# A change to a kernel

A Trainium2 kernel in Tile. Each change is traced through the code before it is run; then its result is given, and at the end why.

## The inputs

From the reference program:

~~~python
D_MODEL = 1024
BATCH = 1
SEQ = 512
DEPTH = 1
GLA_HEADS = 4
GLA_DK = 128
GLA_DV = 256
GLA_GATE_RANK = 16
GLA_GATE_NORM = 16.0
GLA_CHUNK = 64
SWA_HEADS = 16
SWA_KV_HEADS = 4
SWA_HEAD_DIM = 64
SWA_WINDOW = 128
SWA_BLOCK = 128
ROPE_THETA = 500000.0
ROPE_DIM = SWA_HEAD_DIM // 4
PEER_HEADS = 8
PEER_NKEYS = 128
PEER_EXPERTS = PEER_NKEYS * PEER_NKEYS
PEER_QDIM = 256
PEER_TOPK = 16
PEER_TOKEN_BLOCK = 128
NORM_EPS = 1e-6
GLA_KW = GLA_HEADS * GLA_DK
GLA_VW = GLA_HEADS * GLA_DV
SWA_QW = SWA_HEADS * SWA_HEAD_DIM
SWA_KVW = SWA_KV_HEADS * SWA_HEAD_DIM
IN_SPLITS = (GLA_KW, GLA_KW, GLA_VW, GLA_VW, GLA_GATE_RANK, SWA_QW, SWA_KVW, SWA_KVW, D_MODEL, D_MODEL)
IN_WIDTH = sum(IN_SPLITS)
IN_SPLIT_POINTS = tuple(int(v) for v in np.cumsum(IN_SPLITS)[:-1])
kernel_name = 'hybrid_gla_swa_sink_peer'
_drawn_inputs = setup_inputs
def setup_inputs(seed: int = 0) -> dict:
    key = jax.random.key(seed)
    ks = jax.random.split(key, 17)
    f32 = jnp.float32
    nrm = lambda k, shape, scale: jax.random.normal(k, shape, f32) * scale
    return {
        'x': nrm(ks[0], (BATCH, SEQ, D_MODEL), 1.0),
        'norm_mix_g': 1.0 + nrm(ks[1], (DEPTH, D_MODEL), 0.02),
        'w_in': nrm(ks[2], (DEPTH, D_MODEL, IN_WIDTH), D_MODEL ** -0.5),
        'w_gk2': nrm(ks[3], (DEPTH, GLA_GATE_RANK, GLA_KW), GLA_GATE_RANK ** -0.5),
        'b_gk': nrm(ks[4], (DEPTH, GLA_KW), 0.1),
        'gla_norm_g': 1.0 + nrm(ks[5], (DEPTH, GLA_DV), 0.02),
        'q_norm_g': 1.0 + nrm(ks[6], (DEPTH, SWA_HEAD_DIM), 0.02),
        'k_norm_g': 1.0 + nrm(ks[7], (DEPTH, SWA_HEAD_DIM), 0.02),
        'attn_sinks': nrm(ks[8], (DEPTH, SWA_HEADS), 0.1),
        'w_branch_a': nrm(ks[9], (DEPTH, GLA_VW, D_MODEL), GLA_VW ** -0.5),
        'w_branch_b': nrm(ks[10], (DEPTH, SWA_QW, D_MODEL), SWA_QW ** -0.5),
        'w_out': nrm(ks[11], (DEPTH, D_MODEL, D_MODEL), D_MODEL ** -0.5),
        'norm_ffn_g': 1.0 + nrm(ks[12], (DEPTH, D_MODEL), 0.02),
        'w_peer_q': nrm(ks[13], (DEPTH, D_MODEL, PEER_HEADS * PEER_QDIM), D_MODEL ** -0.5),
        'peer_sub_keys': nrm(ks[14], (DEPTH, PEER_HEADS, 2, PEER_NKEYS, PEER_QDIM // 2), (PEER_QDIM // 2) ** -0.5),
        'peer_u': nrm(ks[15], (DEPTH, PEER_EXPERTS, D_MODEL), D_MODEL ** -0.5),
        'peer_v': nrm(ks[16], (DEPTH, PEER_EXPERTS, D_MODEL), D_MODEL ** -0.5),
    }
def setup_inputs(seed=0):
    import zlib
    import numpy as np
    out = dict(_drawn_inputs(seed))
    spreads = {}
    factors = {'norm_mix_g': 3.965,
     'b_gk': 4.169,
     'gla_norm_g': 8.0,
     'q_norm_g': 8.0,
     'k_norm_g': 8.0,
     'attn_sinks': 8.0,
     'norm_ffn_g': 8.0,
     'w_peer_q': 3.943,
     'peer_sub_keys': 3.952,
     'peer_u': 4.374,
     'peer_v': 3.92}
    for name, (base, spread) in spreads.items():
        noise = np.random.default_rng([zlib.crc32(name.encode()), seed]).standard_normal(out[name].shape)
        drawn = base * np.exp(spread * noise) if base else spread * noise
        out[name] = __import__('jax').numpy.asarray(drawn.astype(out[name].dtype))
    for name, factor in factors.items():
        out[name] = (out[name] * factor).astype(out[name].dtype)
    return out
~~~

## The kernel

This version passes the check below. Parts that the changes do not touch are left out, as marked.

~~~python
from contextlib import ExitStack
import numpy as np
import concourse.bass as bass
import concourse.tile as tile
from concourse import mybir
from concourse._compat import with_exitstack
F32 = mybir.dt.float32
F32R = mybir.dt.float32r
BF = mybir.dt.bfloat16
I32 = mybir.dt.int32
U32 = mybir.dt.uint32
AF = mybir.ActivationFunctionType
OP = mybir.AluOpType
AX = mybir.AxisListType
PSUM = bass.MemoryType.PSUM
DRAM = bass.MemoryType.DRAM
D = 1024
T = 512
NT = 4
KB = 8
EPS = 1e-6
NEG = -1e30
SM = dict(gmix=(0, 8), gffn=(8, 16), glag=(16, 18), bgk=(18, 22), qg=(22, 86), kg=(86, 150),
          sink=(150, 166), cos=(166, 198), sin=(198, 230))
NSM = 230
WB = (2, 3)
NGA = 5
NXU = 3
RS = 14
DS = (4, 6, 8, 11, 13, 15, 18, 23)
LO = ((0, 2, 16, 0), (2, 2, 8, 32), (4, 4, 4, 48), (8, 8, 1, 64))
GH = [[f"gk{h}", f"gq{h}", f"gv{h}", f"gv{h}"] for h in range(4)]
UNITS = (["skv"] * 4 + ["glr"] + ["sq"] * 8 + ["gr"] * 8 + ["gb"] * 8
         + GH[0] + GH[1] + ["wb"] * WB[0] + GH[2] + ["wb"] * (WB[1] - WB[0]) + GH[3] + ["wb"] * (8 - WB[1])
         + ["ga"] * NGA + ["wa", "ga"] * (8 - NGA) + ["wa"] * NGA + ["wo"] * 8 + ["wpq"] * 16)
NB = 128
N0 = 33
NOO = 6
AHEAD = 5
LEAD = 17
TAIL = 1
GL = 2
GS = 1
TG = 128
TD = T - TG
NCK = TD // 32
DENSE = [("U", b) for b in range(N0)]
for _b in range(NB):
    DENSE.append(("V", _b))
    if _b + N0 < NB:
        DENSE.append(("U", _b + N0))
@with_exitstack
def tile_block(ctx, tc, xT, wst, smalls, wgk2, keysT, uT, vv, u_rows, v_rows, out):
    nc = tc.nc
    ctx.enter_context(tc.manual_schedule())
    P = ctx.enter_context(tc.tile_pool(name="keep", bufs=1, side="left"))
    PS = ctx.enter_context(tc.tile_pool(name="psum", bufs=1, space=PSUM))
    sF = ctx.enter_context(ExitStack())
    F = sF.enter_context(tc.tile_pool(name="front", bufs=1, side="right"))
    xt = F.tile([128, KB, T], F32, name="xt", tag="gr")
    sm = P.tile([128, NSM], F32, name="sm")
    nc.sync.dma_start(sm, smalls)
    def S(n):
        return sm[:, SM[n][0]:SM[n][1]]
    ones = F.tile([128, 128], F32, name="ones")
    nc.vector.memset(ones, 1.0)
    eps = P.tile([128, 1], F32, name="eps")
    nc.vector.memset(eps, EPS)
    jp = F.tile([128, 128], I32, name="jp")
    nc.gpsimd.iota(jp, pattern=[[1, 128]], base=0, channel_multiplier=-1)
    ident = P.tile([128, 128], F32, name="ident")
    nc.vector.tensor_scalar(ident, jp, 0.0, None, op0=OP.is_equal)
    class Stream:
        def __init__(self, nraw, nsp, ahead):
            self.src, self.raw, self.sp = [], {}, {}
            self.nraw, self.nsp, self.ahead = nraw, nsp, ahead
            self.nd = self.ns = 0
            self.lo_eng = lambda u: nc.gpsimd
            self.defer, self.goal = False, 0
        def dmas(self, n):
            while self.nd < min(n, len(self.src)):
                r = P.tile([128, 1024], F32, name=f"raw{self.nd}", tag="raw", bufs=self.nraw)
                nc.sync.dma_start(r, self.src[self.nd])
                self.raw[self.nd] = r
                self.nd += 1
        def splits(self, n):
            while self.ns < min(n, len(self.src)):
                u = self.ns
                self.dmas(u + 1)
                r = self.raw.pop(u)
                hi = P.tile([128, 1024], F32R, name=f"whi{u}", tag="whi", bufs=self.nsp)
                lo = P.tile([128, 1024], F32R, name=f"wlo{u}", tag="wlo", bufs=self.nsp)
                nc.scalar.copy(hi, r)
                self.lo_eng(u).tensor_tensor(lo, r, hi.bitcast(F32), OP.subtract)
                self.sp[u] = (hi, lo)
                self.ns += 1
        def get(self, u):
            self.dmas(u + self.nraw + 1)
            self.goal = u + 1 + self.ahead
            self.splits(u + 1 if self.defer else self.goal)
            self.dmas(u + self.nraw + 1)
            return self.sp.pop(u)
    st = Stream(3, 3, 2)
# ... lines 104 to 106 left out
        for kind, b in DENSE:
# ... lines 108 to 112 left out
    pos = [0]
    def unit(name):
        assert UNITS[pos[0]] == name, (UNITS[pos[0]], name, pos[0])
        pos[0] += 1
        return st.get(pos[0] - 1)
    mi, nm = [0], [4]
    def mbank(shape=None, dt=F32):
        mi[0] += 1
        return PS.tile(shape or [128, 512], dt, name=f"mm{mi[0]}", tag=f"M{mi[0] % nm[0]}")
    ones_acc = {}
    def split(hi_ap, lo_ap, src, lo_eng=None, hi_eng=None):
        (hi_eng or nc.scalar.copy)(hi_ap, src)
        (lo_eng or nc.gpsimd).tensor_tensor(lo_ap, src, hi_ap.bitcast(F32), OP.subtract)
    def proj(w, act, n=T, c0=0, bank=None, each=None):
        whi, wlo = w
        ahi, alo = act
        ps = bank if bank is not None else mbank()
        whi = whi.rearrange("p (k c) -> p k c", k=KB)
        wlo = wlo.rearrange("p (k c) -> p k c", k=KB)
        for kb in range(KB):
            for i, (a, b) in enumerate(((whi, ahi), (whi, alo), (wlo, ahi))):
                nc.tensor.matmul(ps[:, :n], a[:, kb, :], b[:, kb, c0:c0 + n],
                                 start=(kb == 0 and i == 0), stop=(kb == KB - 1 and i == 2))
            if each is not None:
                each()
        return ps
# ... lines 139 to 151 left out
    def tables(n):
        nc.scalar.preload_act_table_set(n)
    def newton(r, src, sc, m):
        nc.vector.tensor_scalar(m, src, sc, EPS, OP.mult, OP.add)
        nc.vector.tensor_tensor(m, m, r, OP.mult)
        nc.vector.tensor_tensor(m, m, r, OP.mult)
        nc.vector.tensor_scalar(m, m, -0.5, 1.5, OP.mult, OP.add)
        nc.vector.tensor_tensor(r, r, m, OP.mult)
    LNEXP = "natural_log_exp_and_others"
    hhi = P.tile([128, KB, T], F32R, name="hhi", tag="hhi")
    hlo = P.tile([128, KB, T], F32R, name="hlo", tag="hlo")
    sW = ctx.enter_context(ExitStack())
    W = sW.enter_context(tc.tile_pool(name="swa", bufs=1, side="left"))
    Bt = F.tile([128, 4, T], F32, name="Bt", tag="Bt")
    tables(LNEXP)
    st.lo_eng = lambda u: nc.vector if u < 2 else nc.gpsimd
# ... lines 168 to 174 left out
    rb = F.tile([128, T], F32, name="rb", tag="rb")
    rt = F.tile([128, 2, NT], F32, name="rt")
    def x_norm():
        for kb in range(KB):
            s = W.tile([128, T], F32, name="xsq", tag="t2", bufs=6)
# ... lines 180 to 187 left out
        ssq = PS.tile([128, 512], F32, name="ssq", tag="O")
        sst = PS.tile([128, 512], F32, name="sst", tag="PT")
# ... lines 190 to 197 left out
    H = (hhi, hlo)
    mcur = W.tile([128, 128], U32, name="mcur")
    nc.vector.tensor_scalar(mcur, jp, 0.0, None, op0=OP.is_le)
    mprev = W.tile([128, 128], U32, name="mprev")
    nc.vector.tensor_scalar(mprev, jp, 0.0, None, op0=OP.is_gt)
    fcur = W.tile([128, 128], F32, name="fcur")
    nc.vector.tensor_scalar(fcur, jp, 0.0, None, op0=OP.is_ge)
    fprev = W.tile([128, 128], F32, name="fprev")
    nc.vector.tensor_scalar(fprev, jp, 0.0, None, op0=OP.is_lt)
    mbd = F.tile([128, 128], U32, name="mbd")
    nc.vector.tensor_scalar(mbd, jp, 0.0, None, op0=OP.is_ge)
    nc.vector.memset(mbd[0:64, 64:128], 0)
    qg8 = W.tile([128, 64], F32, name="qg8")
    nc.vector.tensor_scalar(qg8, S("qg"), 0.125, None, op0=OP.mult)
    nsink = W.tile([128, 16], F32, name="nsink")
# ... lines 213 to 215 left out
    sq = F.tile([128, NT, 1024], F32, name="sqraw", tag="gb")
    sk = W.tile([128, NT, 256], F32, name="skraw")
    sv = W.tile([128, NT, 256], F32, name="sv")
    qT = F.tile([128, KB, T], F32, name="qT", tag="A16")
    kT = W.tile([128, 2, T], F32, name="kT")
    def heads_norm(raw, nt, t, g):
        nh = 8 // nt
        s = W.tile([128, T], F32, name="hsq", tag="t2", bufs=6)
# ... lines 224 to 226 left out
        ss = W.tile([128, 8], F32, name="hss", tag="hss", bufs=4)
        nc.vector.tensor_reduce(ss, s.rearrange("p (h d) -> p h d", d=64), AX.X, OP.add)
        s1 = W.tile([128, 2, 8], F32, name="hsr", tag="hsr", bufs=4)
# ... lines 230 to 238 left out
        tm = [W.tile([128, nt, nh, 8], F32, name=f"rp{i}", tag="rp", bufs=8) for i in range(4)]
# ... lines 240 to 245 left out
    def transpose_to(dst, srcs, tag):
        p = PS.tile([128, 512], F32, name="tp", tag=tag)
        for i, s in enumerate(srcs):
            nc.tensor.transpose(p[:, i * 128:(i + 1) * 128], s, ident)
        nc.scalar.copy(dst, p[:, :len(srcs) * 128].rearrange("p (a b) -> p a b", b=128))
    def q_prep(c):
        def tr(t):
            transpose_to(qT[:, 4 * c:4 * c + 4, t * 128:(t + 1) * 128],
                         [sq[:, t, (4 * c + i) * 128:(4 * c + i + 1) * 128] for i in range(4)], "PT" if t % 2 else "O")
        for t in range(NT + 2):
            if t < NT:
                heads_norm(sq[:, t:t + 1, c * 512:(c + 1) * 512], 1, t, qg8)
            if t >= 2:
                tr(t - 2)
            yield QP
    QP = 6
    def k_prep():
        def tr(t):
            transpose_to(kT[:, :, t * 128:(t + 1) * 128],
                         [sk[:, t, i * 128:(i + 1) * 128] for i in range(2)], "PT" if t % 2 else "O")
# ... lines 266 to 275 left out
    obh = F.tile([128, KB, T], F32R, name="obh", tag="obh")
    obl = F.tile([128, KB, T], F32R, name="obl", tag="obl")
    def fillers():
        while fill:
            fill.pop(0)()
        st.splits(st.goal)
        st.dmas(st.goal + st.nraw - st.ahead)
    def swa():
        st_ = {}
        def a(i):
            t, kvb, hf = i // 4, (i // 2) % 2, i % 2
            sp = PS.tile([128, 2, 2, 256], F32, name="sp", tag="S2")
# ... lines 288 to 297 left out
            m = W.tile([128, 4, 128], F32, name="sm_", tag="t2", bufs=6)
# ... lines 299 to 307 left out
            stt = W.tile([128, 5, 4], F32, name="stt", tag="stt", bufs=4)
# ... lines 309 to 312 left out
            p = W.tile([128, 4, 128], F32, name="p_", tag="t2", bufs=6)
# ... lines 314 to 320 left out
        def b(i):
            t = i // 4
            p = st_[i]
            pt = PS.tile([128, 4, 128], F32, name="pt", tag="PT")
            for j in range(4):
                nc.tensor.transpose(pt[:, j], p[:, j], ident)
            pc = W.tile([128, 4, 128], F32, name="pc", tag="pc", bufs=2)
            nc.vector.tensor_tensor(pc, pt, fcur[:, None, :].to_broadcast([128, 4, 128]), OP.mult)
            pp = None
            if t:
                pp = W.tile([128, 4, 128], F32, name="pp", tag="pp", bufs=2)
                nc.vector.tensor_tensor(pp, pt, fprev[:, None, :].to_broadcast([128, 4, 128]), OP.mult)
            st_[i] = (pc, pp)
        def c(i):
            t, kvb, hf = i // 4, (i // 2) % 2, i % 2
            pc, pp = st_.pop(i)
            o = PS.tile([128, 2, 128], F32, name="o_", tag="M3" if i % 2 else "O")
# ... lines 338 to 346 left out
        def d(i, o):
            t, kvb, hf = i // 4, (i // 2) % 2, i % 2
            bs = slice(kvb * 4 + hf * 2, kvb * 4 + hf * 2 + 2)
            ts = slice(t * 128, t * 128 + 128)
            split(obh[:, bs, ts], obl[:, bs, ts], o, lo_eng=nc.vector)
# ... lines 352 to 366 left out
    side = []
    def step(n=1):
        for _ in range(n):
            while side:
                try:
                    next(side[0])
                    break
                except StopIteration:
                    side.pop(0)
    def flush():
        while side:
            step()
    wait = [0]
    def tick():
        wait[0] -= 1
        while wait[0] <= 0 and side:
            try:
                wait[0] += next(side[0]) or 4
            except StopIteration:
                side.pop(0)
        wait[0] = max(wait[0], 0)
    side.append(x_norm())
    def evac(dst, src, t, dve=None):
        if t % 2 if dve is None else dve:
            nc.vector.tensor_scalar(dst, src, rt[:, 0, t:t + 1], None, op0=OP.mult)
        else:
            nc.scalar.activation(dst, src, AF.Copy, scale=rt[:, 0, t:t + 1])
# ... lines 394 to 403 left out
    glr = W.tile([16, T], F32, name="glr")
    nc.scalar.copy(glr, ps[0:16, :])
    nc.vector.tensor_tensor(glr, glr, rb[0:16, :], OP.mult)
    wg2 = W.tile([16, T], F32, name="wg2")
    nc.sync.dma_start(wg2, wgk2)
    zm = W.tile([128, T], F32, name="zm")
    nc.gpsimd.memset(zm, 1.0)
    nc.gpsimd.memset(zm.rearrange("p (c s) -> p c s", s=64)[:, :, 0:1], 0.0)
    def decay():
        for h in range(4):
            z = PS.tile([128, T], F32, name="z", tag="PT" if h % 2 else "O")
            nc.tensor.matmul(z, wg2[:, h * 128:(h + 1) * 128], glr, start=True, stop=True)
            az = W.tile([128, T], F32, name="az", tag="t2", bufs=6)
# ... lines 417 to 419 left out
            mz = W.tile([128, T], F32, name="mz", tag="t2", bufs=6)
# ... lines 421 to 433 left out
    gr = F.tile([128, KB, T], F32, name="gr", tag="gr")
    NR = 4
    late, fill = [], []
    def gr_act(d):
        fill.append(lambda: nc.scalar.activation(gb[:, d], gr[:, d], AF.Tanh, scale=0.5))
        late.append(d)
    def gr_late():
        while fill:
            fill.pop(0)()
        while late:
            d = late.pop(0)
            nc.vector.scalar_tensor_tensor(gr[:, d], gb[:, d], 1.0, gr[:, d], OP.add, OP.mult)
    for d in range(8):
        w = unit("gr")
        if d == NR:
            flush()
            gb = F.tile([128, KB, T], F32, name="gb", tag="gb")
# ... lines 451 to 471 left out
    G = sG.enter_context(tc.tile_pool(name="gla", bufs=1, side="right"))
    oT = F.tile([128, 8, T], F32, name="oT", tag="A16")
    am = []
    for i in range(2):
        a_ = G.tile([128, NT, 128], F32, name=f"am{i}")
# ... lines 477 to 479 left out
    def rr_step(n=1):
        for _ in range(n):
            if side:
                g = side.pop(0)
                try:
                    next(g)
                    side.append(g)
                except StopIteration:
                    pass
    def mid():
        n = [0]
        def f():
            n[0] += 1
            if n[0] == 4:
                rr_step(1)
        return f
    def gla_units(h):
        for n in ("gk", "gq"):
            w = unit(f"{n}{h}")
            ps = proj(w, H)
            t_ = G.tile([128, T], F32, name=f"{n}{h}", tag=n, bufs=2)
# ... lines 501 to 504 left out
        v = G.tile([128, NT, 256], F32, name=f"v{h}", tag="v", bufs=2)
# ... lines 506 to 513 left out
    SC = 128 ** -0.5
    def gla(h):
        B = Bt[:, h]
# ... lines 517 to 519 left out
        qt = G.tile([128, T], F32, name="qt", tag="qt", bufs=1)
        kt = G.tile([128, T], F32, name="kt", tag="kt", bufs=1)
        tmp = lambda: G.tile([128, T], F32, name="gt", tag="gt", bufs=3)
# ... lines 523 to 534 left out
        dd = G.tile([128, 8], F32, name="dd", tag="dd", bufs=2)
        nc.scalar.copy(dd, c8(e3)[:, :, 63])
        nc.vector.scalar_tensor_tensor(q, q, SC, e3, OP.mult, OP.mult)
        e4 = tmp()
        nc.scalar.activation(e4, d4, AF.Exp, scale=1.0 / 16)
        nc.gpsimd.tensor_tensor(k, k, e4, OP.mult)
        dt = G.tile([128, NT], F32, name="dt", tag="dt", bufs=2)
# ... lines 542 to 544 left out
        a = PS.tile([128, 2, NT, 128], F32, name="att", tag="S2")
# ... lines 546 to 551 left out
        A = am[h % 2]
# ... lines 553 to 559 left out
        kp = PS.tile([128, 3, 128], F32, name="kp", tag="PT")
        for t in range(3):
            nc.tensor.transpose(kp[:, t], k[:, t * 128:t * 128 + 128], ident)
        ke = G.tile([128, 3, 128], F32, name="ke", tag="ke", bufs=1)
        nc.scalar.copy(ke, kp)
        yield
        s = PS.tile([128, 4, 256], F32, name="st", tag="S2")
# ... lines 567 to 569 left out
        for t in range(3):
            n = G.tile([128, 256], F32, name="state", tag="state", bufs=3)
# ... lines 572 to 577 left out
        for eb in range(2):
            es = slice(eb * 128, eb * 128 + 128)
            o = PS.tile([128, T], F32, name="og", tag="PT" if eb else "O")
# ... lines 581 to 588 left out
        for eb in range(2):
            s_ = G.tile([128, T], F32, name="gsq", tag="gt", bufs=3)
# ... lines 591 to 594 left out
        ss = PS.tile([128, T], F32, name="gss", tag="PT" if h % 2 else "O")
        nc.tensor.matmul(ss, ones, sqs[0], start=True, stop=True)
        tables(LNEXP)
        r = G.tile([128, T], F32, name="grr", tag="gr_", bufs=1)
        nc.scalar.activation(r, ss, AF.Ln, bias=eps, scale=1.0 / 256)
        nc.scalar.activation(r, r, AF.Exp, scale=-0.5)
        newton(r, ss, 1.0 / 256, G.tile([128, T], F32, name="gl", tag="gt", bufs=3))
# ... lines 602 to 605 left out
    def wb_units(ds):
        for d in ds:
            w = unit("wb")
            ps = proj(w, (obh, obl), each=mid())
            nc.vector.scalar_tensor_tensor(gb[:, d], gb[:, d], 1.0, ps, OP.add, OP.mult)
            yield
# ... lines 612 to 630 left out
    gat = F.tile([128, 4, T], F32, name="gat", tag="Bt")
    def ga_unit(d):
        w = unit("ga")
        ps = proj(w, H, each=mid())
        gas[d] = gat[:, d] if d < 4 else gr[:, d - 4]
        nc.vector.tensor_tensor(gas[d], ps, rb, OP.mult)
    def ga_act(d):
        nc.scalar.activation(gas[d], gas[d], AF.Tanh, scale=0.5)
    oah = F.tile([128, KB, T], F32R, name="oah", tag="obh")
    oal = F.tile([128, KB, T], F32R, name="oal", tag="obl")
    def oa_split(d):
        nc.vector.scalar_tensor_tensor(oT[:, d], gr[:, d], 0.5, oT[:, d], OP.mult, OP.mult)
        split(oah[:, d], oal[:, d], oT[:, d], lo_eng=(nc.vector if d % 2 else nc.gpsimd))
# ... lines 644 to 656 left out
    M = sM.enter_context(tc.tile_pool(name="merge", bufs=1, side="right"))
    mh = P.tile([128, KB, T], F32R, name="mh", tag="hhi")
    ml = P.tile([128, KB, T], F32R, name="ml", tag="hlo")
    mrs = {}
    def wa_unit(d):
        w = unit("wa")
        ps = proj(w, (oah, oal))
        r = M.tile([128, T], F32, name="mr", tag="mr", bufs=8)
        nc.vector.scalar_tensor_tensor(r, gas.pop(d), 1.0, ps, OP.add, OP.mult)
        nc.vector.tensor_tensor(r, r, gb[:, d], OP.add)
        mrs[d] = r
# ... lines 668 to 676 left out
    x2 = F.tile([128, KB, T], F32, name="xt2", tag="gr")
    nc.sync.dma_start(x2, xT)
    sM.close()
    bt4 = F.tile([128, 4, T], F32, name="bt4", tag="Bt")
    x1 = F.tile([128, KB, T], F32, name="x1T", tag="A16")
    XP = ctx.enter_context(tc.tile_pool(name="xtok", bufs=1, side="left"))
    DR = ctx.enter_context(tc.tile_pool(name="scratch", bufs=1, space=DRAM))
    ssq = PS.tile([128, 512], F32, name="ssq2", tag="S2")
    xtok = XP.tile([128, D], F32, name="xtok")
    x1s = DR.tile([128, NT, D], F32, name="x1s")
    x1t = F.tile([128, NT, D], F32, name="x1t", tag="gb")
    sR = ctx.enter_context(ExitStack())
    RA = sR.enter_context(tc.tile_pool(name="work", bufs=1, side="left"))
    def slot(dt=F32, name="oo", n=1024):
        return RA.tile([128, n], dt, name=name, tag="oo", bufs=NOO)
# ... lines 692 to 695 left out
    xuh = F.tile([128, KB, T], F32R, name="xuh", tag="obh")
    xul = F.tile([128, KB, T], F32R, name="xul", tag="obl")
    def x1_tail(d):
        if d >= 6:
            nc.tensor.matmul(ssq, ones, sqs.pop(d), start=(d == 6), stop=(d == 7))
        p = PS.tile([128, NT, 128], F32, name="tp", tag="PT" if d % 2 else "O")
        for t in range(NT):
            nc.tensor.transpose(p[:, t], x1[:, d, t * 128:(t + 1) * 128], ident)
        return p
# ... lines 705 to 721 left out
    xh = P.tile([128, KB, T], F32R, name="xh", tag="hhi")
    xl = P.tile([128, KB, T], F32R, name="xl", tag="hlo")
    tables(LNEXP)
    rb = F.tile([128, T], F32, name="rb2", tag="rb")
# ... lines 726 to 730 left out
    xn0 = XP.tile([128, KB, TG], F32, name="xn0", tag="xn0")
    XN, XU = (xh, xl), (xuh, xul)
    qpt = [xtok[:, i * T:(i + 1) * T] for i in range(2)]
    hr, qps = {}, {}
    def xn_hi(kb):
        h = bt4[:, kb % 4]
        nc.vector.scalar_tensor_tensor(h, x1[:, kb], S("gffn")[:, kb:kb + 1], rb, OP.mult, OP.mult)
        nc.scalar.copy(xh[:, kb], h)
        hr[kb] = h
    def xn_lo(kb):
        eng = nc.vector if kb in (1, 3, 6) else nc.gpsimd
        eng.tensor_tensor(xl[:, kb], hr[kb], xh[:, kb].bitcast(F32), OP.subtract)
        nc.scalar.copy(xn0[:, kb], hr.pop(kb)[:, 0:TG])
    def xtok_fill(hf):
        p = PS.tile([128, 512], F32, name="tp", tag="PT" if hf else "O")
        for i in range(4):
            nc.tensor.transpose(p[:, i * 128:(i + 1) * 128], xn0[:, hf * 4 + i], ident)
        nc.scalar.copy(xtok[:, hf * 512:(hf + 1) * 512], p)
    vt, it, w1, w2 = slot(name="vals"), slot(U32, "idx"), slot(name="w1"), slot(name="w2")
    vals, idx = [[x[:, i * 512:(i + 1) * 512].rearrange("p (t h k) -> p t h k", t=NT, h=8) for i in range(2)] for x in (vt, it)]
# ... lines 751 to 753 left out
    posu = w2[:, 0:512].bitcast(U32).rearrange("p (t h k) -> p t h k", t=NT, h=8)
    def top16(jobs):
        for v, ix, src, tmp in jobs:
            nc.vector.max(v[:, 0:8], src)
        for v, ix, src, tmp in jobs:
            nc.vector.max_index(ix[:, 0:8], v[:, 0:8], src)
        for v, ix, src, tmp in jobs:
            nc.vector.match_replace(tmp, v[:, 0:8], src, NEG)
        for v, ix, src, tmp in jobs:
            nc.vector.max(v[:, 8:16], tmp)
        for v, ix, src, tmp in jobs:
            nc.vector.max_index(ix[:, 8:16], v[:, 8:16], tmp)
    def scores(hp):
        qp = qps.pop(hp)
        sc = PS.tile([128, NT, 128], F32, name="sc", tag="PT" if hp % 2 else "O")
        for t in range(NT):
            nc.tensor.matmul(sc[:, t], qp[:, t * 128:(t + 1) * 128], ky[hp // 8][:, hp % 8, :], start=True, stop=True)
        va, ix, hh = vals[hp // 8], idx[hp // 8], hp % 8
# ... lines 772 to 780 left out
    def cands(h):
        top16([(best[:, t, h], posu[:, t, h], cdt[h % 2][:, t], c2t[t]) for t in range(NT)])
    for hp in range(17):
        if hp < 16:
# ... lines 785 to 790 left out
            else:
                nc.scalar.copy(qpt[hp % 2], ps)
            qps[hp] = qpt[hp % 2]
            if hp == 0:
# ... lines 795 to 798 left out
        if hp == NXU - 1:
            sF.close()
            Dn = ctx.enter_context(tc.tile_pool(name="dense", bufs=1, side="right"))
            R = sR.enter_context(tc.tile_pool(name="route", bufs=1, side="left"))
            gate = R.tile([128, NT, 8, 16], F32, name="gate")
            best = gate
            idf = R.tile([128, NT, 16, 16], BF, name="idf")
            idd = R.tile([128, NT, 8, 16], BF, name="idd")
            iof = R.tile([128, 128], F32, name="iof")
            nc.gpsimd.iota(iof, pattern=[[1, 128]], base=0, channel_multiplier=0, allow_small_or_imprecise_dtypes=True)
            qb = Dn.tile([128, 4096], F32, name="qb", tag="gbuf", bufs=2)
            qpt = [qb[:, i * T:(i + 1) * T] for i in range(2)]
        if hp in (5, 6):
            xtok_fill(hp - 5)
        if hp == 7:
            c16 = XP.tile([128, 16, 128], BF, name="c16", tag="xn0")
            clo = XP.tile([128, 16, 128], BF, name="clo")
            for c_, steps in ((c16, ((0, 16, 1, 0),)), (clo, LO)):
                for a0, na, st_, b0 in steps:
                    nc.gpsimd.iota(c_[:, a0:a0 + na], pattern=[[st_, na], [0, 128]], base=b0, channel_multiplier=0,
                                   allow_small_or_imprecise_dtypes=True)
        if hp:
            scores(hp - 1)
        if hp % 2 and hp >= 3:
            cands((hp - 3) // 2)
    cands(7)
    gd = DR.tile([NCK, 128, 4096], F32, name="gd")
    eidx = XP.tile([128, 128], I32, name="eidx")
    wgt = XP.tile([128, 128], F32, name="wgt")
    def tree(dst, m):
        for n in (1, 2, 4):
            nc.vector.tensor_tensor(m[:, 0::2 * n], m[:, 0::2 * n], m[:, n::2 * n], OP.add)
            if n < 4:
                yield
        nc.vector.tensor_tensor(dst, m[:, 0], m[:, 8], OP.add)
    pb = R.tile([128, 2, NT, 128], BF, name="pb")
    pbf = pb.rearrange("p s t x -> p s (t x)")
    def positions():
        pf = posu.rearrange("p t h k -> p (t h k)")
        sl = [slot(dt, "pt_") for dt in (F32, F32, U32)]
        i3, i1, q, q2, m = sl[0][:, 0:512], sl[0][:, 512:], sl[1][:, 0:512], sl[1][:, 512:], sl[2][:, 0:512]
        nc.vector.tensor_scalar(i3, pf, 64.0, 0.75, OP.is_ge, OP.mult)
        nc.vector.tensor_scalar(i1, pf, 32.0, None, OP.is_ge)
        nc.vector.scalar_tensor_tensor(q, pf, 48.0, i3, OP.is_ge, OP.add)
        nc.vector.scalar_tensor_tensor(q2, q, 0.5, i1, OP.mult, OP.add)
        nc.vector.tensor_scalar(m, q2, -8.0, 15.0, OP.mult, OP.add)
        nc.vector.tensor_tensor(m, m, pf, OP.bitwise_and)
        nc.vector.tensor_copy(pbf[:, 1], m)
    def eq_mult(t, sd):
        eq = R.tile([128, 16, 128], BF, name="eq", tag="eq", bufs=1)
        nc.vector.tensor_tensor(eq, pb[:, sd, t, None, :].to_broadcast([128, 16, 128]), c16 if sd else clo,
                                OP.is_equal if sd else OP.is_ge)
        e4 = eq.rearrange("p a (h k) -> p a h k", k=16)
        ix = (idf[:, t, 1:16:2, :] if sd else idd[:, t]).rearrange("p h a -> p a h")
        nc.vector.tensor_tensor(e4, e4, ix[:, :, :, None].to_broadcast([128, 16, 8, 16]), OP.mult)
        return eq
    def decode(t):
        ij = R.tile([128, 2, 128], F32, name="ij", tag="ij", bufs=2)
        for sd in range(2):
            eq = eq_mult(t, sd)
            yield
            yield from tree(ij[:, sd], eq)
        gf = gate[:, t].rearrange("p h k -> p (h k)")
        if t == 0:
            nc.vector.scalar_tensor_tensor(eidx, ij[:, 0], 128.0, ij[:, 1], OP.mult, OP.add)
            nc.vector.tensor_copy(wgt, gf)
            return
        yield
        p = PS.tile([128, 3, 128], F32, name="ijp", tag="PT")
        for i, s_ in enumerate((ij[:, 0], ij[:, 1], gf)):
            nc.tensor.transpose(p[:, i], s_, ident)
        ijg = R.tile([128, 3, 128], F32, name="ijg", tag="ijg", bufs=2)
        nc.scalar.copy(ijg, p)
        ijgs[t] = ijg
    ijgs, hot, gbs = {}, {}, {}
    def onehot(n):
        t, t0 = n // 32 + 1, (n % 32) * 4
        ijg = ijgs[t]
        o = slot(F32, "oh").rearrange("p (s k x) -> p s k x", s=2, k=4)
        for k in range(4):
            c = [ijg[:, r, t0 + k:t0 + k + 1] for r in range(3)]
            nc.vector.tensor_scalar(o[:, 0, k], iof, c[1], None, op0=OP.is_equal)
            nc.vector.tensor_scalar(o[:, 1, k], iof, c[0], c[2], OP.is_equal, OP.mult)
        hot[n] = o
    def gmm(n):
        c, q = n // 8, n % 8
        if q == 0:
            gbs[c] = Dn.tile([128, 128, 32], F32, name="gbuild", tag="gbuf", bufs=2)
        o = hot.pop(n)
        p = PS.tile([128, 4, 128], F32, name="gp", tag=("M2", "M3", "O")[n % 3])
        for k in range(4):
            nc.tensor.matmul(p[:, k], o[:, 0, k], o[:, 1, k], start=True, stop=True)
        nc.scalar.copy(gbs[c].rearrange("p i t -> p t i")[:, q * 4:q * 4 + 4, :], p)
        if q == 7:
            g = gbs.pop(c).rearrange("p i t -> p (i t)")
            for x0, x1_ in ((0, 256), (256, 4096)) if c == NCK - 1 else ((0, 4096),):
                nc.scalar.dma_start(gd[c, :, x0:x1_], g[:, x0:x1_])
    def route():
        b32 = gate.rearrange("p t h k -> p (t h) k")
        for i in range(2):
            nc.scalar.copy(idf[:, :, 8 * i:8 * i + 8], idx[i])
        id0 = idf[:, :, 0:16:2, :]
        nc.scalar.copy(idd[:, :, :, 0], id0[:, :, :, 0])
        nc.vector.tensor_tensor(idd[:, :, :, 1:16], id0[:, :, :, 1:16], id0[:, :, :, 0:15], OP.subtract)
        nc.vector.tensor_copy(pbf[:, 0], posu.rearrange("p t h k -> p (t h k)"))
        positions()
        mx = R.tile([128, 32], F32, name="gmax")
        nc.vector.tensor_copy(mx, b32[:, :, 0])
        nc.vector.tensor_tensor(b32, b32, mx[:, :, None].to_broadcast([128, 32, 16]), OP.subtract)
        nc.scalar.activation(b32, b32, AF.Exp)
        yield
        d1 = decode(1)
        for _ in range(7):
            next(d1)
        ss = R.tile([128, 32], F32, name="gsum")
        nc.vector.tensor_reduce(ss, b32, AX.X, OP.add)
        nc.vector.reciprocal(ss, ss)
        nc.vector.tensor_tensor(b32, b32, ss[:, :, None].to_broadcast([128, 32, 16]), OP.mult)
        yield
        next(d1, None)
        n = 32 * (NT - 1)
        for i in range(AHEAD):
            onehot(i)
        yield
        dec = None
        for i in range(n):
            if i % 32 == DS[0]:
                dec = decode((i // 32 + 2) % NT)
            if dec is not None and i % 32 in DS:
                next(dec, None)
            if i + AHEAD < n:
                onehot(i + AHEAD)
            gmm(i)
            yield
    def gather():
        hd = XP.tile([128, 128], F32, name="hd")
        acc = Lt.tile([128, D], F32, name="acc")
        def issue(rows, g):
            b_ = Dn.tile([128, 4, D], F32, name="rows", tag="gbuf", bufs=2)
            for i in range(4):
                nc.gpsimd.indirect_dma_start(
                    out=b_[:, i], out_offset=None, in_=rows,
                    in_offset=bass.IndirectOffsetOnAxis(ap=eidx[:, 4 * g + i:4 * g + i + 1], axis=0))
            return b_
        todo = [(u_rows, g) for g in range(32)] + [(v_rows, g) for g in range(32)]
        nxt = issue(*todo[0])
        yield
        for n, (rows, g) in enumerate(todo):
# ... lines 947 to 951 left out
            if n == 32:
                nc.scalar.activation(hd, hd, AF.Gelu)
                nc.vector.tensor_tensor(wgt, wgt, hd, OP.mult)
            for i in range(4):
                s_ = 4 * g + i
                if n < 32:
                    nc.vector.scalar_tensor_tensor(cur[:, i], cur[:, i], 1.0, xtok, OP.mult, OP.mult,
                                                   accum_out=hd[:, s_:s_ + 1])
                else:
                    nc.vector.scalar_tensor_tensor(acc, cur[:, i], wgt[:, s_:s_ + 1], acc, OP.mult, OP.add)
                yield
        nc.sync.dma_start(out[0:128, :], acc)
    ring, gts, ws, accs = {}, {}, {}, []
    def get():
        pos[0] += 1
        return st.get(pos[0] - 1)
    def h_step(b, each=None):
        w = get()
        bank = PS.tile([128, 512], F32, name="hp", tag=f"M{b % 2}")
        ps = proj(w, XN, n=TD, c0=TG, bank=bank, each=each)
        g = Dn.tile([128, TD], F32, name="ring", tag="ring", bufs=N0 + 1)
        nc.scalar.activation(g, ps[:, :TD], AF.Gelu)
        ring[b] = g
    def g_load(q):
        g = Lt.tile([128, NCK, 128], F32, name="gt", tag="gt", bufs=2)
        nc.sync.dma_start(g, gd[:, :, q * 128:(q + 1) * 128].rearrange("c j x -> j c x"))
        gts[q] = g
    def w_step(b):
        if b % 4 == 0 and b // 4 + 1 < NB // 4:
            g_load(b // 4 + 1)
        g = gts[b // 4].rearrange("p c (i t) -> p c i t", t=32)[:, :, b % 4, :]
        wr = Lt.tile([128, TD], F32, name="wr", tag="wr", bufs=1)
        nc.vector.tensor_tensor(wr.rearrange("p (c t) -> p c t", t=32),
                                ring.pop(b).rearrange("p (c t) -> p c t", t=32), g, OP.mult)
        hi = Lt.tile([128, TD], F32R, name="wh", tag="wh", bufs=2)
        lo = Lt.tile([128, TD], F32R, name="wl", tag="wl", bufs=2)
        nc.scalar.copy(hi, wr)
        nc.vector.tensor_tensor(lo, wr, hi.bitcast(F32), OP.subtract)
        ws[b] = (hi, lo)
    def v_step(b):
        vh_, vl_ = get()
        hi, lo = ws.pop(b)
        for t in range(TD // 128):
            ts = slice(t * 128, t * 128 + 128)
            for i, (a, v_) in enumerate(((hi, vh_), (lo, vh_), (hi, vl_))):
                for hf in range(2):
                    nc.tensor.matmul(accs[2 * t + hf], a[:, ts], v_[:, hf * 512:(hf + 1) * 512],
                                     start=(b == 0 and i == 0), stop=(b == NB - 1 and i == 2))
    base = len(UNITS)
    st.lo_eng = lambda u: (nc.vector if LEAD - 2 <= u - base <= N0 + 2 else nc.gpsimd if u < base or DENSE[u - base][0] == "U" or (DENSE[u - base][1] > NB - N0 and u % 2) else nc.vector)
    r_ = route()
    per = 32 * (NT - 1) / (N0 - LEAD - TAIL) / KB
    due = [0.0]
    def feed():
        due[0] += per
        while due[0] >= 1:
            due[0] -= 1
            next(r_, None)
    for b in range(N0):
        h_step(b, feed if LEAD <= b < N0 - TAIL else None)
        if b in (RS, RS + 1, LEAD - 1):
            next(r_)
        if b == N0 - TAIL - 1:
# ... lines 1015 to 1017 left out
            Lt = ctx.enter_context(tc.tile_pool(name="late", bufs=1, side="right"))
            side.append(gather())
        if b == N0 - GL:
            g_load(0)
        if b == N0 - GS:
            step()
    big = PS.tile([128, 2, 512], F32, name="oacc", tag="S2")
    accs += [big[:, 0], big[:, 1]] + [PS.tile([128, 512], F32, name="oa_", tag=tg) for tg in ("PT", "O", "M2", "M3")]
    w_step(0)
    gacc = 0.0
    for b in range(NB):
        if b + 1 < NB:
            w_step(b + 1)
        v_step(b)
        if b == NB - 8:
            flush()
            xr = Dn.tile([128, 4, D], F32, name="xr", tag="gbuf", bufs=2)
            nc.sync.dma_start(xr[:, 0:NT - 1], x1s[:, 1:NT])
        if b + N0 < NB:
            h_step(b + N0)
        gacc += 2.4 if b + N0 < NB else 1.0
        while gacc >= 1:
            gacc -= 1
            step()
    flush()
    for t in range(TD // 128):
        for hf in range(2):
            c = slice(hf * 512, (hf + 1) * 512)
            nc.vector.tensor_tensor(xr[:, t, c], xr[:, t, c], accs[2 * t + hf], OP.add)
            nc.sync.dma_start(out[(t + 1) * 128:(t + 2) * 128, c], xr[:, t, c])
def layout(inputs):
    f = np.float32
    A = {k: np.asarray(v) for k, v in inputs.items()}
# ... lines 1051 to 1053 left out
    gq, gk, gv, gr, _, sq, sk, sv, ga, gb = [win[:, o[j]:o[j + 1]] for j in range(10)]
# ... lines 1055 to 1059 left out
    sq = sq[:, cols]
    def ws(w):
        n = w.shape[1] // 128
        return w.reshape(8, 128, n, 128).transpose(2, 1, 0, 3).reshape(n, 128, 1024)
    def tm(w, kk):
        n = w.shape[1]
        return w.reshape(8 // kk, kk, 128, n).transpose(0, 2, 1, 3).reshape(8 // kk, 128, kk * n)
# ... lines 1067 to 1087 left out
    U, V = A["peer_u"][0], A["peer_v"][0]
    C = np.ascontiguousarray
# ... lines 1090 to 1100 left out
def kernel(**inputs):
# ... lines 1102 to 1105 left out
    for name, a in layout(inputs).items():
        arrays[f"in_{name}_dram"] = a
        args.append(nc.dram_tensor(f"in_{name}_dram", a.shape, mybir.dt.from_np(a.dtype), kind="ExternalInput").ap())
    args.append(nc.dram_tensor("out_0_dram", (T, D), F32, kind="ExternalOutput").ap())
# ... lines 1110 to 1114 left out
~~~

## The check

Each version is built for the chip and then run in the instruction-level simulator with its race detector on. The run must end, and the outputs must be finite and agree with the reference within bounds. A version can fail by a data race, a semaphore race, a deadlock, NaN or inf, wrong values, a read of memory that it has not written, or a refusal by the build. The simulator fills memory that was never written with NaN and refuses most reads of bytes that still belong to an earlier tile. Tile gives a tile its slot at its first write; tiles of one tag take their slots in the order in which the code first writes them, while other ready work may be reordered; a deadlock over slots is found when the kernel is built.

## Change 1, to the kernel above

~~~diff
--- before.py
+++ after.py
@@ -26,7 +26,7 @@
 WB = (2, 3)
 NGA = 5
 NXU = 3
-RS = 14
+RS = (4, 6, 7)
 DS = (4, 6, 8, 11, 13, 15, 18, 23)
 LO = ((0, 2, 16, 0), (2, 2, 8, 32), (4, 4, 4, 48), (8, 8, 1, 64))
 GH = [[f"gk{h}", f"gq{h}", f"gv{h}", f"gv{h}"] for h in range(4)]
@@ -34,21 +34,33 @@
          + GH[0] + GH[1] + ["wb"] * WB[0] + GH[2] + ["wb"] * (WB[1] - WB[0]) + GH[3] + ["wb"] * (8 - WB[1])
          + ["ga"] * NGA + ["wa", "ga"] * (8 - NGA) + ["wa"] * NGA + ["wo"] * 8 + ["wpq"] * 16)
 NB = 128
-N0 = 33
+N0 = 48
+NRING = 32
 NOO = 6
 AHEAD = 5
-LEAD = 17
-TAIL = 1
+LEAD = 11
+TAIL = 3
 GL = 2
 GS = 1
+WA = 2
 TG = 128
 TD = T - TG
 NCK = TD // 32
-DENSE = [("U", b) for b in range(N0)]
-for _b in range(NB):
-    DENSE.append(("V", _b))
-    if _b + N0 < NB:
-        DENSE.append(("U", _b + N0))
+def dense_order():
+    seq = [("U", b) for b in range(N0)]
+    occ, nu = NRING, N0
+    for b in range(NB):
+        if b == 0:
+            occ -= WA
+        if b + WA < NB and not NRING <= b + WA < N0:
+            occ -= 1
+        seq.append(("V", b))
+        if nu < NB and occ < NRING:
+            seq.append(("U", nu))
+            nu += 1
+            occ += 1
+    return seq
+DENSE = dense_order()
 @with_exitstack
 def tile_block(ctx, tc, xT, wst, smalls, wgk2, keysT, uT, vv, u_rows, v_rows, out):
     nc = tc.nc
@@ -802,8 +814,8 @@
             R = sR.enter_context(tc.tile_pool(name="route", bufs=1, side="left"))
             gate = R.tile([128, NT, 8, 16], F32, name="gate")
             best = gate
-            idf = R.tile([128, NT, 16, 16], BF, name="idf")
-            idd = R.tile([128, NT, 8, 16], BF, name="idd")
+            idf = R.tile([128, NT, 2, 16, 8], BF, name="idf")
+            idd = R.tile([128, NT, 16, 8], BF, name="idd")
             iof = R.tile([128, 128], F32, name="iof")
             nc.gpsimd.iota(iof, pattern=[[1, 128]], base=0, channel_multiplier=0, allow_small_or_imprecise_dtypes=True)
             qb = Dn.tile([128, 4096], F32, name="qb", tag="gbuf", bufs=2)
@@ -822,7 +834,8 @@
         if hp % 2 and hp >= 3:
             cands((hp - 3) // 2)
     cands(7)
-    gd = DR.tile([NCK, 128, 4096], F32, name="gd")
+    gd = DR.tile([NB // 4, 128, NCK, 128], F32, name="gd")
+    hs = DR.tile([N0 - NRING, 128, TD], F32, name="hs")
     eidx = XP.tile([128, 128], I32, name="eidx")
     wgt = XP.tile([128, 128], F32, name="wgt")
     def tree(dst, m):
@@ -833,6 +846,8 @@
         nc.vector.tensor_tensor(dst, m[:, 0], m[:, 8], OP.add)
     pb = R.tile([128, 2, NT, 128], BF, name="pb")
     pbf = pb.rearrange("p s t x -> p s (t x)")
+    def kh(v):
+        return v.rearrange("p (t k h) -> p t k h", t=NT, h=8)
     def positions():
         pf = posu.rearrange("p t h k -> p (t h k)")
         sl = [slot(dt, "pt_") for dt in (F32, F32, U32)]
@@ -843,14 +858,14 @@
         nc.vector.scalar_tensor_tensor(q2, q, 0.5, i1, OP.mult, OP.add)
         nc.vector.tensor_scalar(m, q2, -8.0, 15.0, OP.mult, OP.add)
         nc.vector.tensor_tensor(m, m, pf, OP.bitwise_and)
-        nc.vector.tensor_copy(pbf[:, 1], m)
+        nc.vector.tensor_copy(kh(pbf[:, 1]), m.rearrange("p (t h k) -> p t k h", t=NT, h=8))
     def eq_mult(t, sd):
         eq = R.tile([128, 16, 128], BF, name="eq", tag="eq", bufs=1)
         nc.vector.tensor_tensor(eq, pb[:, sd, t, None, :].to_broadcast([128, 16, 128]), c16 if sd else clo,
                                 OP.is_equal if sd else OP.is_ge)
-        e4 = eq.rearrange("p a (h k) -> p a h k", k=16)
-        ix = (idf[:, t, 1:16:2, :] if sd else idd[:, t]).rearrange("p h a -> p a h")
-        nc.vector.tensor_tensor(e4, e4, ix[:, :, :, None].to_broadcast([128, 16, 8, 16]), OP.mult)
+        e4 = eq.rearrange("p a (k h) -> p a k h", h=8)
+        ix = idf[:, t, 1] if sd else idd[:, t]
+        nc.vector.tensor_tensor(e4, e4, ix[:, :, None, :].to_broadcast([128, 16, 16, 8]), OP.mult)
         return eq
     def decode(t):
         ij = R.tile([128, 2, 128], F32, name="ij", tag="ij", bufs=2)
@@ -858,14 +873,16 @@
             eq = eq_mult(t, sd)
             yield
             yield from tree(ij[:, sd], eq)
-        gf = gate[:, t].rearrange("p h k -> p (h k)")
+        gf = gate[:, t].rearrange("p h k -> p k h")
         if t == 0:
             nc.vector.scalar_tensor_tensor(eidx, ij[:, 0], 128.0, ij[:, 1], OP.mult, OP.add)
-            nc.vector.tensor_copy(wgt, gf)
+            nc.vector.tensor_copy(wgt.rearrange("p (k h) -> p k h", h=8), gf)
             return
         yield
+        gk = R.tile([128, 128], F32, name="gkh", tag="gkh")
+        nc.vector.tensor_copy(gk.rearrange("p (k h) -> p k h", h=8), gf)
         p = PS.tile([128, 3, 128], F32, name="ijp", tag="PT")
-        for i, s_ in enumerate((ij[:, 0], ij[:, 1], gf)):
+        for i, s_ in enumerate((ij[:, 0], ij[:, 1], gk)):
             nc.tensor.transpose(p[:, i], s_, ident)
         ijg = R.tile([128, 3, 128], F32, name="ijg", tag="ijg", bufs=2)
         nc.scalar.copy(ijg, p)
@@ -875,10 +892,11 @@
         t, t0 = n // 32 + 1, (n % 32) * 4
         ijg = ijgs[t]
         o = slot(F32, "oh").rearrange("p (s k x) -> p s k x", s=2, k=4)
+        nc.vector.tensor_tensor(o[:, 0], iof[:, None, :].to_broadcast([128, 4, 128]),
+                                ijg[:, 1, t0:t0 + 4][:, :, None].to_broadcast([128, 4, 128]), OP.is_equal)
         for k in range(4):
-            c = [ijg[:, r, t0 + k:t0 + k + 1] for r in range(3)]
-            nc.vector.tensor_scalar(o[:, 0, k], iof, c[1], None, op0=OP.is_equal)
-            nc.vector.tensor_scalar(o[:, 1, k], iof, c[0], c[2], OP.is_equal, OP.mult)
+            nc.vector.tensor_scalar(o[:, 1, k], iof, ijg[:, 0, t0 + k:t0 + k + 1], ijg[:, 2, t0 + k:t0 + k + 1],
+                                    OP.is_equal, OP.mult)
         hot[n] = o
     def gmm(n):
         c, q = n // 8, n % 8
@@ -890,17 +908,18 @@
             nc.tensor.matmul(p[:, k], o[:, 0, k], o[:, 1, k], start=True, stop=True)
         nc.scalar.copy(gbs[c].rearrange("p i t -> p t i")[:, q * 4:q * 4 + 4, :], p)
         if q == 7:
-            g = gbs.pop(c).rearrange("p i t -> p (i t)")
-            for x0, x1_ in ((0, 256), (256, 4096)) if c == NCK - 1 else ((0, 4096),):
-                nc.scalar.dma_start(gd[c, :, x0:x1_], g[:, x0:x1_])
+            g = gbs.pop(c).rearrange("p (q i) t -> p q (i t)", i=4)
+            for x0, x1_ in ((0, 2), (2, 32)) if c == NCK - 1 else ((0, 32),):
+                nc.scalar.dma_start(gd[x0:x1_, :, c].rearrange("q j x -> j q x"), g[:, x0:x1_])
     def route():
         b32 = gate.rearrange("p t h k -> p (t h) k")
         for i in range(2):
-            nc.scalar.copy(idf[:, :, 8 * i:8 * i + 8], idx[i])
-        id0 = idf[:, :, 0:16:2, :]
-        nc.scalar.copy(idd[:, :, :, 0], id0[:, :, :, 0])
-        nc.vector.tensor_tensor(idd[:, :, :, 1:16], id0[:, :, :, 1:16], id0[:, :, :, 0:15], OP.subtract)
-        nc.vector.tensor_copy(pbf[:, 0], posu.rearrange("p t h k -> p (t h k)"))
+            for sd in range(2):
+                nc.scalar.copy(idf[:, :, sd, :, 4 * i:4 * i + 4], idx[i][:, :, sd::2, :].rearrange("p t h a -> p t a h"))
+        nc.scalar.copy(idd[:, :, 0], idf[:, :, 0, 0])
+        nc.vector.tensor_tensor(idd[:, :, 1:16], idf[:, :, 0, 1:16], idf[:, :, 0, 0:15], OP.subtract)
+        yield
+        nc.vector.tensor_copy(kh(pbf[:, 0]), posu.rearrange("p t h k -> p t k h"))
         positions()
         mx = R.tile([128, 32], F32, name="gmax")
         nc.vector.tensor_copy(mx, b32[:, :, 0])
@@ -961,35 +980,52 @@
                     nc.vector.scalar_tensor_tensor(acc, cur[:, i], wgt[:, s_:s_ + 1], acc, OP.mult, OP.add)
                 yield
         nc.sync.dma_start(out[0:128, :], acc)
-    ring, gts, ws, accs = {}, {}, {}, []
-    def get():
+    ring, gts, wrs, ws, accs = {}, {}, {}, {}, []
+    def get(kind, b):
+        assert DENSE[pos[0] - base] == (kind, b)
         pos[0] += 1
         return st.get(pos[0] - 1)
     def h_step(b, each=None):
-        w = get()
+        w = get("U", b)
         bank = PS.tile([128, 512], F32, name="hp", tag=f"M{b % 2}")
         ps = proj(w, XN, n=TD, c0=TG, bank=bank, each=each)
-        g = Dn.tile([128, TD], F32, name="ring", tag="ring", bufs=N0 + 1)
+        if NRING <= b < N0:
+            g = Dn.tile([128, TD], F32, name="hw", tag="hw", bufs=2)
+        else:
+            g = Dn.tile([128, TD], F32, name="ring", tag="ring", bufs=NRING)
+            ring[b] = g
         nc.scalar.activation(g, ps[:, :TD], AF.Gelu)
-        ring[b] = g
+        if NRING <= b < N0:
+            nc.scalar.dma_start(hs[b - NRING], g)
+    def h_load(b):
+        if NRING <= b < N0:
+            ring[b] = Lt.tile([128, TD], F32, name="hr", tag="hr", bufs=3)
+            nc.sync.dma_start(ring[b], hs[b - NRING])
     def g_load(q):
         g = Lt.tile([128, NCK, 128], F32, name="gt", tag="gt", bufs=2)
-        nc.sync.dma_start(g, gd[:, :, q * 128:(q + 1) * 128].rearrange("c j x -> j c x"))
+        nc.sync.dma_start(g, gd[q])
         gts[q] = g
-    def w_step(b):
+    def w_a(b):
+        if b >= NB:
+            return
         if b % 4 == 0 and b // 4 + 1 < NB // 4:
             g_load(b // 4 + 1)
         g = gts[b // 4].rearrange("p c (i t) -> p c i t", t=32)[:, :, b % 4, :]
-        wr = Lt.tile([128, TD], F32, name="wr", tag="wr", bufs=1)
+        wr = Lt.tile([128, TD], F32, name="wr", tag="wr", bufs=2)
         nc.vector.tensor_tensor(wr.rearrange("p (c t) -> p c t", t=32),
                                 ring.pop(b).rearrange("p (c t) -> p c t", t=32), g, OP.mult)
-        hi = Lt.tile([128, TD], F32R, name="wh", tag="wh", bufs=2)
-        lo = Lt.tile([128, TD], F32R, name="wl", tag="wl", bufs=2)
+        hi = Lt.tile([128, TD], F32R, name="wh", tag="wh", bufs=3)
         nc.scalar.copy(hi, wr)
+        wrs[b] = (wr, hi)
+    def w_b(b):
+        if b >= NB:
+            return
+        wr, hi = wrs.pop(b)
+        lo = Lt.tile([128, TD], F32R, name="wl", tag="wl", bufs=3)
         nc.vector.tensor_tensor(lo, wr, hi.bitcast(F32), OP.subtract)
         ws[b] = (hi, lo)
     def v_step(b):
-        vh_, vl_ = get()
+        vh_, vl_ = get("V", b)
         hi, lo = ws.pop(b)
         for t in range(TD // 128):
             ts = slice(t * 128, t * 128 + 128)
@@ -998,7 +1034,7 @@
                     nc.tensor.matmul(accs[2 * t + hf], a[:, ts], v_[:, hf * 512:(hf + 1) * 512],
                                      start=(b == 0 and i == 0), stop=(b == NB - 1 and i == 2))
     base = len(UNITS)
-    st.lo_eng = lambda u: (nc.vector if LEAD - 2 <= u - base <= N0 + 2 else nc.gpsimd if u < base or DENSE[u - base][0] == "U" or (DENSE[u - base][1] > NB - N0 and u % 2) else nc.vector)
+    st.lo_eng = lambda u: (nc.gpsimd if u - base < RS[1] else nc.vector)
     r_ = route()
     per = 32 * (NT - 1) / (N0 - LEAD - TAIL) / KB
     due = [0.0]
@@ -1009,7 +1045,7 @@
             next(r_, None)
     for b in range(N0):
         h_step(b, feed if LEAD <= b < N0 - TAIL else None)
-        if b in (RS, RS + 1, LEAD - 1):
+        if b in RS or b == LEAD - 1:
             next(r_)
         if b == N0 - TAIL - 1:
             for _ in r_:
@@ -1023,22 +1059,32 @@
             step()
     big = PS.tile([128, 2, 512], F32, name="oacc", tag="S2")
     accs += [big[:, 0], big[:, 1]] + [PS.tile([128, 512], F32, name="oa_", tag=tg) for tg in ("PT", "O", "M2", "M3")]
-    w_step(0)
-    gacc = 0.0
-    for b in range(NB):
-        if b + 1 < NB:
-            w_step(b + 1)
+    for b in range(WA):
+        w_a(b)
+        w_b(b)
+    gacc, todo = 0.0, list(DENSE[N0:])
+    def work(g):
+        nonlocal gacc
+        gacc += g
+        while gacc >= 1:
+            gacc -= 1
+            step()
+    for n, (kind, b) in enumerate(todo):
+        if kind == "U":
+            h_step(b)
+            work(1.5)
+            continue
+        paired = n + 1 < len(todo) and todo[n + 1][0] == "U"
+        h_load(b + WA + 2)
+        w_a(b + WA)
+        work(0.7 if paired else 0.4)
+        w_b(b + WA)
         v_step(b)
-        if b == NB - 8:
+        work(0.7 if paired else 0.4)
+        if b == NB - 6:
             flush()
             xr = Dn.tile([128, 4, D], F32, name="xr", tag="gbuf", bufs=2)
             nc.sync.dma_start(xr[:, 0:NT - 1], x1s[:, 1:NT])
-        if b + N0 < NB:
-            h_step(b + N0)
-        gacc += 2.4 if b + N0 < NB else 1.0
-        while gacc >= 1:
-            gacc -= 1
-            step()
     flush()
     for t in range(TD // 128):
         for hf in range(2):
~~~

### Trace

1. Hunks, in order.
 - `RS` becomes (4, 6, 7); `N0` 33 to 48; new `NRING = 32`, `WA = 2`; `LEAD` 11, `TAIL` 3. `dense_order()` rebuilds the U/V stream.
 - `idf` becomes [128,4,2,16,8] and `idd` [128,4,16,8]; routing slots are reordered from (h k) to (k h).
 - `gd` becomes [32,128,12,128]; new DRAM tile `hs` [16,128,384].
 - `kh`, `positions`, `eq_mult`, `decode` and `wgt` follow the new order; new tile `gkh`.
 - `onehot` merges four compares into one `tensor_tensor`.
 - `gmm` writes the new `gd` layout; `route` gains a yield.
 - `h_step` spills U32..47 through tag `hw`; `h_load` reads them back into `hr`; `w_step` splits into `w_a` and `w_b`, with `wr` 2, `wh` 3 and `wl` 3 buffers.
 - `lo_eng` is simplified; the final loop follows `DENSE[N0:]`; `xr` moves to b = NB-6.

2. Does the dense order visit every U once? `occ` starts at 32. At b=0 it drops by 2, then by 1 to 29, and U48 makes it 30. For b=1..29 each V frees one and a U refills one. At b=30, b+WA=32 is spilled, so nothing is freed: U78 makes 31, then b=31 with U79 makes 32. V32..V45 have no U. At b=46, `w_a(48)` frees one and U80 follows; the pairing runs to V93 with U127. All 128 U's appear, and `assert DENSE[pos[0] - base] == (kind, b)` agrees, since the loop emits U0..47 and then `DENSE[N0:]`.

3. Can the 32-slot ring starve? U0..31 fill it; U32..47 take `hw`. U48 is the 33rd ring tile and needs ring 0 gone: `w_a(0)`, `w_a(1)` and `w_a(2)` were all emitted before it. U79 (j=31) needs ring 31, read by `w_a(31)` at V29, while U79 comes after V31. U80 needs U48's slot, read by `w_a(48)` at V46 ahead of U80. U127 needs U95's slot, read by `w_a(95)` at V93, also ahead. Every reuse follows its last reader in code order, and no engine queue waits on later work.

4. Is each ring value present when read? `w_a(48)` at V46 reads U48 from V0. `w_a(80)` at V78 reads U80 from V46. `w_a(127)` at V125 reads U127 from V93. Spills: `h_load(b + WA + 2)` loads 32 at V28, and `w_a(32)` reads at V30; the last load, 47, is at V43 and is read at V45. `ring[b]` gets that name in `h_load`, so `ring.pop(b)` finds it.

5. Can `hr`, `wr`, `wh` or `wl` deadlock? At V28+j the load of 32+j coexists with 30+j and 31+j, which is three buffers; the slot's previous reader ran at the previous V. `wr` lives from `w_a` to `w_b` within one trip. `wh` for b+2 coexists with b and b+1, which is three; b-1 was used by `v_step(b-1)`. `wl` is the same. These close on the counts.

6. Is `hs` ordered? `nc.scalar.dma_start(hs[b - NRING], g)` writes a DRAM tile from a pool and `nc.sync.dma_start(ring[b], hs[b - NRING])` reads it. The Trainium skill's DMA page says queue placement does not order such a pair and that a completion wait is needed. Both name the same tile and the same rows, so the tracked read-after-write supplies that wait. U33 to U47 reuse `hw` against the DMA's read in the same way.

7. Does the `gd` rewrite keep the elements? Old index: c, j, i*32+t, with q covering i=4q..4q+3. The source is now `"p (q i) t -> p q (i t)"` with i=4, giving [128,32,128]; (i t) has strides 32 and 1 and merges. The destination `gd[x0:x1_, :, c]` as j q x is [128,n,128]. `g_load` takes `gd[q]`, [128,12,128], equal to `gt`. For c=11 the pieces 0:2 and 2:32 cover all 32. Each run is 512 bytes, 4096 runs in all over 16 engines, far under 65,535.

8. Does the (k h) reorder stay consistent? `idx[i]` is [128,4,8,16], and `sd::2` picks four heads, so [t,a,h] = [4,16,4] fills `idf[:, :, sd, :, 4*i:4*i+4]`. With i = hp//8 this is head 4i.. as the old stride-2 rows were. `idd` takes a=0 whole and differences for 1..15. `pbf` through `kh` holds slot k*8+h on both sides. `eq` as a (k h) multiplies `ix[:, :, None, :]` of [16,1,8], and `tree` sums over a. Deltas and partial sums stay within 127, exact in BF. `eidx`, `wgt`, `ij` and `gk` all share slot k*8+h, and the contraction over slots in `gmm` is indifferent to order. Operands have at most three free dims.

9. Do the yields still line up? Route yields after `idd`, after Exp, after the normalisation and after the five onehots; it is stepped at b=4, 6, 7 and 10: four for four. `decode(1)` yields 3+3+1=7, matching `range(7)`, so `gk` copies the gate after the normalising multiply, on the closing `next(d1, None)`. t=2 and 3 need eight nexts and `DS` has eight; t=0 needs seven, done at i=82. `onehot(32)` is issued at i=27, after 23. Feed covers b=11..44, 34*8=272 calls for 96 trips; the drain at b=N0-TAIL-1=44 takes any remainder.

10. Is `onehot` legal? `o[:, 0]` is [128,4,128]; `iof` and `ijg[:, 1, t0:t0 + 4]` broadcast to it, both SBUF at partition 0. `gkh` has one buffer, rewritten for t=2 only after the t=1 transposes read it.

11. Space while routing, in padded bytes. P: 928+32+512+36864+32768=71104. XP: 4096*3+512*3=13824. RA: 24576. R: 17152+512 for `gkh`=17664. Dn: 32768+49152+3072=84992, as before. Total 212160 against about 212800 bytes (about 208 KiB); about 640 bytes remain on the printed tiles. Lines 692-695 and 751-753 are left out; the six `oo` slots match four named ones plus keys, without proof.

12. Space after `Lt` opens: Lt is 12288+3072+3*4608+4096=33280, giving 71104+13824+84992+33280=203200. This presumes `sR` closes in the left-out lines 1015-1017, which the change does not touch.

13. Stream and queues: `whi` for u+2 reuses u-1's slot, whose matmuls are already emitted; `lo_eng` returns a valid engine for every u. `work` declares `nonlocal gacc`, assigned in the enclosing function. `flush()` at V122 ends the gather before `xr` takes a `gbuf` slot, and the U's ended at V93. PSUM tags are unchanged: `hp` on M0/M1, accumulators on S2, PT, O, M2 and M3.

14. Weighing: no fault was found. The riskiest new access is the reload of spilled activations from `hs`, closed by `nc.sync.dma_start(ring[b], hs[b - NRING])` on the same tracked tile two trips ahead of its reader. The remaining doubt is the routing margin of about 640 bytes. The forecast is a pass.

Verdict before the run: it passes the check (chance of passing: 85 in 100).

### Result

The version passed the check. It also gave the right result on a Trainium2 chip.

## Why change 1 passed

A near version deadlocked:

~~~text
DeadlockException: Deadlock detected!
Tile rows_8975 (needed by I-8978, InstDMACopy from kernel.py::958) is waiting for a slot of tag 'gbuf' of pool 'dense' (bufs=2); all of that tag's slots are held by rows_8752, rows_8893.
Tile ring_8891 (needed by I-8892, InstActivation from kernel.py::997) is waiting for a slot of tag 'ring' (without tag= or offset=, a tile's tag is its name) of pool 'dense' (bufs=4); all of that tag's slots are held by ring_8592, ring_8660, ring_8743, ring_8824.
Tile raw156_9000 (needed by I-9001, InstDMACopy from kernel.py::95) is waiting for a slot of tag 'raw' of pool 'keep' (bufs=3); all of that tag's slots are held by raw153_8860, raw154_8917, raw155_8941.
[cut]
~~~

From that version to this one (the hunks that bear on the fault; 2 others are left out):

~~~diff
--- before.py
+++ after.py
@@ -36,5 +36,5 @@
 NB = 128
 N0 = 48
-NR = 32
+NRING = 32
 NOO = 6
 AHEAD = 5
@@ -49,12 +49,12 @@
 def dense_order():
     seq = [("U", b) for b in range(N0)]
-    occ, nu = NR, N0
+    occ, nu = NRING, N0
     for b in range(NB):
         if b == 0:
             occ -= WA
-        if b + WA < NB and not NR <= b + WA < N0:
+        if b + WA < NB and not NRING <= b + WA < N0:
             occ -= 1
         seq.append(("V", b))
-        if nu < NB and occ < NR:
+        if nu < NB and occ < NRING:
             seq.append(("U", nu))
             nu += 1
@@ -990,16 +990,16 @@
         bank = PS.tile([128, 512], F32, name="hp", tag=f"M{b % 2}")
         ps = proj(w, XN, n=TD, c0=TG, bank=bank, each=each)
-        if NR <= b < N0:
+        if NRING <= b < N0:
             g = Dn.tile([128, TD], F32, name="hw", tag="hw", bufs=2)
         else:
-            g = Dn.tile([128, TD], F32, name="ring", tag="ring", bufs=NR)
+            g = Dn.tile([128, TD], F32, name="ring", tag="ring", bufs=NRING)
             ring[b] = g
         nc.scalar.activation(g, ps[:, :TD], AF.Gelu)
-        if NR <= b < N0:
-            nc.scalar.dma_start(hs[b - NR], g)
+        if NRING <= b < N0:
+            nc.scalar.dma_start(hs[b - NRING], g)
     def h_load(b):
-        if NR <= b < N0:
+        if NRING <= b < N0:
             ring[b] = Lt.tile([128, TD], F32, name="hr", tag="hr", bufs=3)
-            nc.sync.dma_start(ring[b], hs[b - NR])
+            nc.sync.dma_start(ring[b], hs[b - NRING])
     def g_load(q):
         g = Lt.tile([128, NCK, 128], F32, name="gt", tag="gt", bufs=2)
~~~

The riskiest place is the activation ring, whose size must be at least the occupancy that `dense_order()` assumed. `bufs=NRING` keeps it right: 32 slots, and U80 takes U48's slot only after `w_a(48)` at V46.

The near version wrote `bufs=NR`. `dense_order()` stands at module level and read `NR = 32`, but `tile_block` assigns its own `NR = 4`, and `h_step` inside it read that one. The message prints `(bufs=4)` for tag `ring`.

So U0..U3 went to the ring and U4..U47 were spilled. `w_a(0)` to `w_a(3)` freed those slots by V1, and U48..U51 filled them. The next ring tile, U52 after V4, needs U48's slot, and U48 is read only by `w_a(48)` at V46, far later in the code. The message holds four ring tiles and a fifth waiting. `raw153_8860`, made just before `ring_8891`, fits U52: 93 units, dense index 57, prefetch to dense index 60. The `rows` and `raw` waits likely follow from this stall.

The deciding rule comes from the code, Python's name scoping, with the message's `bufs=4` as witness. The build stopped, so no program existed. In the passing version the local `NR` still serves `if d == NR:` and no longer touches the ring.

The trace in hindsight. Step 3 decided it, with step 2: U48..U127 recount to 32 slots, each freed before reuse. They used `NRING` without asking which scope supplies it; no other `NRING` is printed.

Step 6 is false in "U33 to U47 reuse `hw`": with `bufs=2`, U32 and U33 take the two slots, so reuse begins at U34.

The other figures stand, including 212160 bytes, about 640 spare, and 203200. Step 9 is right that seven nexts stop before `gk`, so the gate is copied after normalisation.

Steps 11 and 12 rested on left-out lines (the `oo` slots, the closing of `sR`). The pass settles that space sufficed and that the `hs` round trip and `gd` layout give right values.

To carry over. When a change adds a module constant that a function nested in the kernel also uses, look for an assignment of that name in the enclosing function. Then check that the tag's `bufs` is no smaller than the occupancy that the schedule was built with.
